# A change to a kernel

A Trainium2 kernel in raw Bass. Each change is traced through the code before it is run; then its result is given, and at the end why.

## The inputs

From the reference program:

~~~python
D_MODEL = 1024
BATCH = 1
SEQ = 256
DEPTH = 2
GRID_W = 64
CTX_LEN = 256
N_MIXERS = 3
EPS = 1e-6
ROPE_BASE = 10000.0
Q_BLOCK = 128
N_MOD = 6
MLA_HEADS = 8
MLA_NOPE = 128
MLA_ROPE = 64
MLA_V = 128
MLA_Q_RANK = 384
MLA_KV_RANK = 256
HG_HEADS = 8
HG_DK = D_MODEL // HG_HEADS
HG_DV = D_MODEL // HG_HEADS
HG_CHUNK = 64
DF_HEADS = 8
DF_DQK = D_MODEL // (2 * DF_HEADS)
DF_DV = 2 * DF_DQK
D_FF = -(-(8 * D_MODEL) // (3 * 256)) * 256
N_MLA = (DEPTH + N_MIXERS - 1) // N_MIXERS
N_HG = (DEPTH + N_MIXERS - 2) // N_MIXERS
N_DF = DEPTH // N_MIXERS
A_HEADS = 8
A_KV_HEADS = 2
A_GROUP = A_HEADS // A_KV_HEADS
A_HEAD_DIM = 64
A_WIDTH = A_HEADS * A_HEAD_DIM
A_KV_WIDTH = A_KV_HEADS * A_HEAD_DIM
A_SCALE = A_HEAD_DIM ** -0.5
ROPE_THETA = 10000.0
ROPE_FREQS = A_HEAD_DIM // 4
B_GROUPS = 4
B_WIDTH = D_MODEL // 2
B_GROUP_DIM = B_WIDTH // B_GROUPS
POOL_WINDOWS = (2, 4, 8, 16)
EVEN_IN = A_WIDTH + 2 * A_KV_WIDTH + B_WIDTH
EVEN_OUT = A_WIDTH + B_WIDTH
C_HEADS = 16
def setup_inputs(seed=0):
    out = dict(first_inputs(seed))
    for name, value in second_inputs(seed + 1).items():
        if name != "x":
            out[name + "_2"] = value
    return out
def setup_inputs(seed=0):
    import zlib
    import numpy as np
    out = dict(_drawn_inputs(seed))
    spreads = {}
    factors = {'norm1_w': 4.713,
     'norm2_w': 5.658,
     'mla_q_norm_w': 8.0,
     'mla_kv_norm_w': 8.0,
     'mla_qn_w': 8.0,
     'mla_qr_w': 8.0,
     'mla_kn_w': 8.0,
     'mla_kr_w': 8.0,
     'hg_o_norm_w': 25.567,
     'a_q_gain_2': 64.0,
     'a_k_gain_2': 63.711,
     'na_rel_bias_2': 27.593,
     'moe_b_group_2': 64.0,
     'moe_b_expert_2': 58.384,
     'ctx_2': 4.573,
     'c_ctx_2': 5.497,
     'ada_b_2': 8.0,
     'norm_mix_g_2': 6.349,
     'norm_ffn_g_2': 8.0,
     'pool_w_2': 4.028,
     'pool_scale_2': 8.0,
     'odd_w_in_2': 3.927,
     'odd_w_out_2': 3.906,
     'moe_w_group_2': 6.681,
     'moe_w_expert_2': 6.608,
     'moe_w1_2': 6.276,
     'moe_w3_2': 5.834,
     'moe_w2_2': 5.814}
    for name, (base, spread) in spreads.items():
        noise = np.random.default_rng([zlib.crc32(name.encode()), seed]).standard_normal(out[name].shape)
        drawn = base * np.exp(spread * noise) if base else spread * noise
        out[name] = jnp.asarray(drawn.astype(out[name].dtype))
    for name, factor in factors.items():
        out[name] = (out[name] * factor).astype(out[name].dtype)
    return out
~~~

## The kernel

This version passes the check below. Parts that the changes do not touch are left out, as marked.

~~~python
import math
import numpy as np
import concourse.bass as bass
from concourse import mybir
F32 = mybir.dt.float32
I32 = mybir.dt.int32
ALU = mybir.AluOpType
ACT = mybir.ActivationFunctionType
AX = mybir.AxisListType
P = 128
D = 1024
KD = D // P
S = 256
T = 2 * S
NT = T // P
GRID = 64
FF = 2816
FB = FF // P
# ... lines 19 to 25 left out
NG, EPG, DE = 4, 8, 512
NE = NG * EPG
NR = NG + NE
CAP = 64
EPS = 1e-6
LEVELS = 8
SLOTS = 6
# ... lines 33 to 43 left out
    at, out = 0, {}
# ... lines 45 to 96 left out
    put("slot", np.tile(np.arange(CAP), (P, 1)))
    put("prior", np.tile(np.arange(EPG, 0, -1), (P, 1)))
    put("rounds", np.tile(np.arange(8) * CAP, (P, 1)))
# ... lines 100 to 102 left out
class Signal:
    def __init__(self, nc, name):
        self.sem = nc.alloc_semaphore(name)
        self.base = FIRST
    def at(self, n):
        return n + self.base
    def passed(self, n):
        self.base += n
# ... lines 111 to 117 left out
def build(nc, io, out, upto=99):
    act_, dve_, pe_ = nc.scalar, nc.vector, nc.tensor
    def sb(name, shape, dtype=F32):
        return nc.alloc_sbuf_tensor(name, shape, dtype)
    X = sb("X", [P, KD, T])
    A = sb("A", [P, KD, T])
    RING = sb("RING", [P, SLOTS, SLOT])
    BIG = sb("BIG", [P, FB * T])
    WORK = sb("WORK", [P, KD * T])
# ... lines 127 to 135 left out
    PB = nc.alloc_psum_tensor("PB", [P, 8, T], F32)
    def con(name):
        return CST[:, CON[name][0]:CON[name][1]]
# ... lines 139 to 141 left out
    IDENT, ONES, PAIR, TURN, TRI = (con(n) for n in ("ident", "ones", "pair", "turn", "tri"))
    COS, SIN = con("cos"), con("sin")
    signals = {}
    def sig(name):
        if name not in signals:
            signals[name] = Signal(nc, name)
        return signals[name]
    loaded = [sig(f"loaded{s}") for s in range(SLOTS)]
    used = [sig(f"used{s}") for s in range(SLOTS)]
    for name in ("inputs_in", "stored", "dve_step", "act_step", "squared", "summed", "rooted", "normed",
                 "rotated", "roped", "mod_summed", "silu_made", "h_made", "drained", "projected",
                 "scored", "peaked", "exped", "shared", "flipped", "turned", "weighted", "carried",
                 "staged", "gated", "forgot", "logged", "summed_up", "decayed", "spread", "levelled",
                 "levels_ready", "kx_flipped", "kx_copied", "state_made", "state_copied", "products",
                 "attended", "read_out", "biased", "bias_in", "pooled", "pool_copied", "mixed",
# ... lines 157 to 163 stand in the diff
    def rows(w, a, b):
        return w[:, a:b].rearrange("(k p) n -> p k n", p=P)
    def passed(**counts):
        for name, n in counts.items():
            signals[name].passed(n)
    def half(w):
        return slice(w * S, (w + 1) * S)
    with nc.Block() as block:
        @block.sync
        def _(sp):
            for s in signals.values():
                sp.sem_inc(s.sem, FIRST)
    with nc.Block() as block:
        @block.sync
        def _(sp):
            for dst, name in ((CS, "cvec"), (V, "vecs"), (CST, "consts")):
                flat = dst[:] if len(dst.shape) == 2 else dst[:].rearrange("p a b c -> p (a b c)")
                sp.dma_start(flat, io[name]).then_inc(sig("inputs_in").sem, 16)
            for w, name in enumerate(("xT", "ctxT")):
                sp.dma_start(X[:, :, half(w)], io[name].rearrange("(k p) t -> p k t", p=P)) \
                    .then_inc(sig("inputs_in").sem, 16)
        @block.scalar
        def _(act):
            act.wait_ge(sig("inputs_in").sem, sig("inputs_in").at(5 * 16))
            act_.activation(CS[:], CS[:], ACT.Silu).then_inc(sig("staged").sem, 1)
    passed(inputs_in=80, staged=1)
    def modulations():
# ... lines 191 to 193 left out
        with nc.Block() as block:
            @block.sync
            def _(sp):
                for n, (_, w) in enumerate(layers):
                    cut = w.rearrange("(a k p) (n c) -> p n a k c", a=2, p=P, c=T)
                    with sp.Fori(0, turns) as i:
                        for s in range(SLOTS):
                            sp.wait_ge(used[s].sem, used[s].at(turns * n + i))
                            sp.dma_start(tile(s, 4, T), cut[:, chunks * i + s // 2, s % 2]).then_inc(loaded[s].sem, 16)
            @block.tensor
            def _(pe):
                for n, (b, _) in enumerate(layers):
                    with pe.Fori(0, turns) as i:
                        turn = turns * n + i
                        def multiply(j):
                            for a in range(2):
                                s = 2 * j + a
                                pe.wait_ge(loaded[s].sem, loaded[s].at(16 * (turn + 1)))
                                for k in range(4):
                                    last = pe_.matmul(PB[32 * k:32 * k + 32, 1 + j, :], CS[:, b, 4 * a + k, :],
                                                      tile(s, 4, T)[:, k, :], start=a == 0, stop=a == 1)
                                last.then_inc(used[s].sem, 1)
                        def turn_over(j):
# ... lines 217 to 221 left out
                            last.then_inc(sig("mod_flipped").sem, 1)
# ... lines 223 to 229 left out
            def _(act):
                for n in range(len(layers)):
                    with act.Fori(0, turns) as i:
                        turn = turns * n + i
                        for j in range(chunks):
                            act.wait_ge(used[2 * j + 1].sem, used[2 * j + 1].at(turn + 1))
                            act.wait_ge(sig("mod_flipped").sem, sig("mod_flipped").at(chunks * (turn - 1) + j + 1))
                            act_.activation(ROW[:, j, :], PB[:, 1 + j, :], ACT.Copy).then_inc(sig("drained").sem, 1)
            @block.vector
            def _(dve):
                dve.wait_ge(sig("mod_flipped").sem, sig("mod_flipped").at(4 * turns * chunks))
                bias = vec("ada_b").unsqueeze(2).broadcast_to([P, 192, 2])
                dve_.tensor_tensor(MODS[:].rearrange("p l n w -> p (l n) w"),
                                   PB[:, 0, 0:384].rearrange("p (n w) -> p n w", w=2), bias, ALU.add) \
                    .then_inc(sig("mod_summed").sem, 1)
# ... lines 245 to 247 left out
        passed(mod_summed=1, mod_flipped=4 * turns * chunks, drained=4 * turns * chunks)
    def piece(layer, i, k, w):
        return MODS[:, layer, KD * i + k, w:w + 1]
    def act_squares(items, n):
        j = 0
        for src, _, _, _, _, _, r in items:
# ... lines 254 to 261 left out
        for src, _, _, total, ones, _, r in items:
# ... lines 263 to 270 left out
        for j, (src, _, _, total, _, width, r) in enumerate(items):
# ... lines 272 to 274 left out
    def dve_norms(dve, items, n):
# ... lines 276 to 279 left out
        last.then_inc(sig("inverted").sem, 1)
        dve.wait_ge(sig("inverted").sem, sig("inverted").at(n + 1))
        for j, (src, dst, gains, _, _, _, r) in enumerate(items):
# ... lines 283 to 286 left out
        last.then_inc(sig("normed").sem, 1)
    def pe_turns(pe, items, norm, n):
        pe.wait_ge(sig("normed").sem, sig("normed").at(norm + 1))
# ... lines 290 to 301 left out
    def modulated_norm(gain, layer, shift, scale, t):
        items = [([X[:, k, 0:t] for k in range(KD)], None, None, PB[:, 0, 0:t], ONES, D, P)]
        streams = t // S
        with nc.Block() as block:
            @block.scalar
            def _(act):
                act_squares(items, 0)
                act_roots(act, items, 0)
                for w in range(1, streams):
                    for k in range(KD):
                        act.wait_ge(sig("spread").sem, sig("spread").at(k + 1))
                        act_.activation(A[:, k, half(w)], A[:, k, half(w)], ACT.Identity,
                                        bias=piece(layer, shift, k, w), scale=GAIN[:, w, k:k + 1])
            @block.tensor
            def _(pe):
                pe_sums(pe, items, 0)
            @block.vector
            def _(dve):
# ... lines 320 to 334 left out
                last.then_inc(sig("normed").sem, 1)
        passed(squared=1, summed=1, rooted=1, dve_step=2, spread=KD, normed=1)
    def add_product(w, nk, src, layer, gate, t):
        n = nk // 2
        pairs = (n - 2) // 2
        cut = w.rearrange("(n k p) c -> n p k c", k=2, p=P)
        tail = list(range(1 + 2 * pairs, n))
        with nc.Block() as block:
            @block.sync
            def _(sp):
                def load(s, i, turn):
                    sp.wait_ge(used[s].sem, used[s].at(turn))
                    sp.dma_start(tile(s, 2, D), cut[i]).then_inc(loaded[s].sem, 16)
# ... lines 348 to 354 left out
            def _(pe):
                def multiply(s, i, turn, first, final):
                    pe.wait_ge(loaded[s].sem, loaded[s].at(16 * (turn + 1)))
                    for r in range(2):
                        for m in range(KD):
                            last = pe_.matmul(PB[:, m, 0:t], tile(s, 2, D)[:, r, m * P:(m + 1) * P],
                                              src(2 * i + r), start=first and r == 0, stop=final and r == 1)
                    last.then_inc(used[s].sem, 1)
# ... lines 363 to 369 left out
            def _(dve):
# ... lines 371 to 377 left out
                last.then_inc(sig("added").sem, 1)
# ... lines 379 to 382 left out
        passed(added=1)
    def feed_forward(w1, w3, w2, layer, t):
        hidden = BIG[:, 0:FB * T].rearrange("p (n t) -> p n t", t=T)
        turns = FB // 2
        with nc.Block() as block:
            @block.sync
            def _(sp):
                cuts = [w.rearrange("(k p) (n c) -> p n k c", p=P, c=P) for w in (w1, w3)]
                with sp.Fori(0, turns) as i:
                    for s in range(2):
                        sp.wait_ge(used[s].sem, used[s].at(i))
                        for j, cut in enumerate(cuts):
                            sp.dma_start(tile(s, KD, P, j * KD * P), cut[:, 2 * i + s]).then_inc(loaded[s].sem, 16)
            @block.tensor
            def _(pe):
                with pe.Fori(0, turns) as i:
                    for s in range(2):
                        pe.wait_ge(loaded[s].sem, loaded[s].at(32 * (i + 1)))
# ... lines 401 to 407 left out
            def _(act):
                with act.Fori(0, turns) as i:
                    for s in range(2):
                        act.wait_ge(used[s].sem, used[s].at(i + 1))
                        act.wait_ge(sig("h_made").sem, sig("h_made").at(2 * i + s - 1))
                        act_.activation(SIL[:, s, 0:t], PB[:, 2 * s, 0:t], ACT.Silu).then_inc(sig("silu_made").sem, 1)
            @block.vector
            def _(dve):
                with dve.Fori(0, turns) as i:
                    for s in range(2):
                        dve.wait_ge(sig("silu_made").sem, sig("silu_made").at(2 * i + s + 1))
                        dve_.tensor_tensor(hidden[:, 2 * i + s, 0:t], PB[:, 2 * s + 1, 0:t], SIL[:, s, 0:t],
                                           ALU.mult).then_inc(sig("h_made").sem, 1)
# ... lines 421 to 423 left out
        passed(silu_made=FB, h_made=FB)
# ... lines 425 to 428 left out
            def _(sp):
                sp.dma_start(out.rearrange("(k p) t -> p k t", p=P), x).then_inc(sig("stored").sem, 16)
                sp.wait_ge(sig("stored").sem, sig("stored").at(16))
        passed(stored=16)
# ... lines 433 to 437 left out
    def own(at, k, n=T):
# ... lines 439 to 442 left out
    def pe_attend(pe, n, tiles, pairs, values, r):
# ... lines 444 to 455 left out
        pe.wait_ge(sig("turned").sem, sig("turned").at(n + 1))
# ... lines 457 to 474 left out
    def act_attend(act, n, tiles, scale, scores, r, dst):
# ... lines 476 to 484 left out
        last.then_inc(sig("turned").sem, 1)
        act.wait_ge(sig("weighted").sem, sig("weighted").at(n + 1))
        act_.activation(dst, PB[r, 0, 0:tiles * P], ACT.Copy).then_inc(sig("carried").sem, 1)
# ... lines 488 to 490 left out
    def mla(gate_layer):
# ... lines 492 to 509 left out
        with nc.Block() as block:
            @block.gpsimd
            def _(pool):
                nc.gpsimd.memset(QRT[ROPE:P], 0.0).then_inc(sig("cleared").sem, 1)
            @block.sync
            def _(sp):
                for s in range(3):
                    sp.dma_start(tile(s, KD, widths[s]), rows(w_in, s * S, s * S + widths[s])) \
                        .then_inc(loaded[s].sem, 16)
                cq = w_uq.rearrange("(k p) (h n) -> p h k n", p=P, n=dims)
                ckv = w_ukv.rearrange("(k p) (h n) -> p h k n", p=P, n=2 * P)
                with sp.Fori(0, HEADS) as h:
                    sp.wait_ge(used[0].sem, used[0].at(h + 1))
                    sp.dma_start(tile(0, 3, dims), cq[:, h]).then_inc(loaded[0].sem, 16)
                    sp.dma_start(tile(0, 2, 2 * P, 3 * dims), ckv[:, h]).then_inc(loaded[0].sem, 16)
# ... lines 525 to 536 left out
                pe.wait_ge(sig("normed").sem, sig("normed").at(1))
# ... lines 538 to 540 left out
                pe.wait_ge(sig("cleared").sem, sig("cleared").at(1))
# ... lines 542 to 565 left out
                act.wait_ge(sig("normed").sem, sig("normed").at(1))
# ... lines 567 to 593 left out
        passed(cleared=1, squared=HEADS + 2, summed=HEADS + 2, rooted=HEADS + 2, inverted=HEADS + 2, normed=HEADS + 2, rotated=HEADS + 1,
               roped=HEADS + 1, dve_step=1 + each * HEADS, **{n: HEADS for n in ATTEND})
        add_product(io["mla_w_o"][0], KD, lambda i: OT[:, i, :], gate_layer, 2, T)
    def even_mixer(layer):
# ... lines 598 to 607 left out
        with nc.Block() as block:
            @block.sync
            def _(sp):
                for s, c in ((1, 2 * S), (2, 3 * S), (3, 4 * S)):
                    sp.dma_start(tile(s, KD, S), rows(w_in, c, c + S)).then_inc(loaded[s].sem, 16)
                for g in range(2):
                    sp.wait_ge(used[0].sem, used[0].at(g))
                    sp.dma_start(tile(0, KD, S), rows(w_in, g * S, (g + 1) * S)).then_inc(loaded[0].sem, 16)
                sp.wait_ge(sig("roped").sem, sig("roped").at(3))
                sp.dma_start(pool_w, io["pool_w_2"][0].rearrange("g c d -> c g d")).then_inc(sig("bias_in").sem, 16)
            @block.tensor
            def _(pe):
                pe.wait_ge(loaded[1].sem, loaded[1].at(16))
# ... lines 621 to 634 left out
                for s in (2, 3):
                    pe.wait_ge(loaded[s].sem, loaded[s].at(16))
# ... lines 637 to 643 left out
                for g in range(2):
                    pe.wait_ge(loaded[0].sem, loaded[0].at(16 * (g + 1)))
# ... lines 646 to 677 left out
            def _(act):
# ... lines 679 to 682 left out
                for s in (2, 3):
                    act.wait_ge(used[s].sem, used[s].at(1))
                    act_.activation(U[:, :, (s - 2) * S:(s - 1) * S],
                                    PB[:, 2 * s - 4:2 * s - 2, :].rearrange("p a (b c) -> p (a b) c", b=2),
                                    ACT.Copy).then_inc(sig("drained").sem, 1)
# ... lines 688 to 695 left out
                for g in range(4):
                    act.wait_ge(sig("pooled").sem, sig("pooled").at(g + 1))
                    act_.activation(MIX[:, g % 2, :], PB[:, g % 2, :], ACT.Copy).then_inc(sig("pool_copied").sem, 1)
# ... lines 699 to 717 left out
        passed(squared=3, summed=3, rooted=3, inverted=3, normed=3, rotated=3, roped=3, drained=2, bias_in=16, pooled=4,
               pool_copied=4, projected=4, mixed=4, dve_step=3 + 2 * 8, **{n: 8 for n in ATTEND})
        add_product(io["even_w_out_2"][0], KD, lambda i: OT[:, i, :], layer, 2, T)
    def odd_mixer(layer):
# ... lines 722 to 728 left out
        with nc.Block() as block:
            @block.sync
            def _(sp):
                with sp.Fori(0, KD) as m:
                    sp.wait_ge(used[0].sem, used[0].at(m))
                    for j in range(2):
                        sp.dma_start(tile(0, KD, P, j * D), parts[j][:, m]).then_inc(loaded[0].sem, 16)
                    sp.wait_ge(used[1].sem, used[1].at(m))
                    sp.dma_start(tile(1, KD, P), parts[2][:, m]).then_inc(loaded[1].sem, 16)
# ... lines 738 to 740 left out
            def _(pe):
                with pe.Fori(0, KD) as m:
                    pe.wait_ge(sig("carried").sem, sig("carried").at(2 * m))
                    pe.wait_ge(loaded[0].sem, loaded[0].at(32 * (m + 1)))
# ... lines 745 to 750 left out
                    pe.wait_ge(loaded[1].sem, loaded[1].at(16 * (m + 1)))
# ... lines 752 to 798 left out
        passed(biased=2 * KD, bias_in=16 * KD, staged=KD, act_step=2 * KD, dve_step=each * KD,
               **{n: 2 * KD for n in ATTEND})
        add_product(io["odd_w_out_2"][0], KD, lambda i: OT[:, i, 0:S], layer, 2, S)
    def hgrn2(layer):
        OTH = BIG[:, 0:KD * S].rearrange("p (k t) -> p k t", t=S)
        at = [KD * S]
        def take(k, n):
            a = BIG[:, at[0]:at[0] + k * n]
            at[0] += k * n
            return a if k == 1 else a.rearrange("p (k n) -> p k n", k=k)
# ... lines 809 to 823 left out
        with nc.Block() as block:
            @block.sync
            def _(sp):
                with sp.Fori(0, HEADS) as h:
                    for s, parts in ((0, (0, 1)), (1, (2, 3)), (2, (4,))):
                        sp.wait_ge(used[s].sem, used[s].at(h))
                        for j, i in enumerate(parts):
                            sp.dma_start(tile(s, KD, P, j * D), w_in[:, i, h]).then_inc(loaded[s].sem, 16)
            @block.tensor
            def _(pe):
# ... lines 834 to 837 left out
                with pe.Fori(0, HEADS) as h:
                    pe.wait_ge(sig("read_out").sem, sig("read_out").at(h))
                    pe.wait_ge(loaded[0].sem, loaded[0].at(32 * (h + 1)))
                    by_feature(PB[:, 0, 0:S], tile(0, KD, P), S)
                    by_feature(PB[:, 1, :], tile(0, KD, P, D), T).then_inc(used[0].sem, 1)
                    pe.wait_ge(loaded[1].sem, loaded[1].at(32 * (h + 1)))
# ... lines 844 to 849 left out
                    pe.wait_ge(loaded[2].sem, loaded[2].at(16 * (h + 1)))
# ... lines 851 to 880 left out
            def _(act):
                act.wait_ge(sig("act_step").sem, sig("act_step").at(1))
                act_.activation(SMALL[:, 0:2 * KD], LBD, ACT.Sigmoid)
                act_.activation(SMALL[:, 2 * KD:4 * KD], LBD, ACT.Sigmoid, scale=-1.0).then_inc(sig("staged").sem, 1)
                with act.Fori(0, HEADS) as h:
# ... lines 886 to 891 left out
                    act_.activation(KK, z, ACT.Sigmoid, scale=-1.0).then_inc(sig("gated").sem, 1)
                    act.wait_ge(sig("forgot").sem, sig("forgot").at(h + 1))
                    act_.activation(LF, LF, ACT.Ln).then_inc(sig("logged").sem, 1)
                    for d in range(2):
# ... lines 896 to 901 left out
                        act_.activation(EX[:, S:T], CUM[:, S:T], ACT.Exp, **ctx).then_inc(sig("exped").sem, 1)
                        act.wait_ge(sig("levelled").sem, sig("levelled").at(n + 1))
                        act_.activation(LV, LV, ACT.Abs).then_inc(sig("absed").sem, 1)
                        act.wait_ge(sig("absed").sem, sig("absed").at(n + 1))
                        act_.activation(LV, LV, ACT.Exp, scale=-1.0).then_inc(sig("group_exped").sem, 1)
                        act.wait_ge(sig("kx_flipped").sem, sig("kx_flipped").at(n + 1))
                        act_.activation(KXT.rearrange(flat), PB[:, 4, 0:S], ACT.Copy).then_inc(sig("kx_copied").sem, 1)
                        act.wait_ge(sig("state_made").sem, sig("state_made").at(n + 1))
                        act_.activation(ST[:, d, :], PB[:, 4, S:S + P], ACT.Copy).then_inc(sig("state_copied").sem, 1)
# ... lines 911 to 914 left out
            def _(dve):
# ... lines 916 to 918 left out
                dve_.memset(ROOT[:, 2, :], 1.0).then_inc(sig("added").sem, 1)
                dve.wait_ge(sig("added").sem, sig("added").at(1))
                with dve.Fori(0, HEADS) as h:
# ... lines 922 to 930 left out
                    for d in range(2):
# ... lines 932 to 951 left out
                        dve_.tensor_tensor(QI[:, d, :], QS, EX[:, 0:S], ALU.mult).then_inc(sig("decayed").sem, 1)
                        dve.wait_ge(sig("group_exped").sem, sig("group_exped").at(n + 1))
# ... lines 954 to 968 left out
                    dve.wait_ge(sig("normed").sem, sig("normed").at(h + 1))
                    dve_.tensor_tensor(OTH[:, h, :], EX[:, 0:S], SG, ALU.mult).then_inc(sig("read_out").sem, 1)
                    assert chain.n == each, chain.n
        for s in range(3):
            used[s].passed(HEADS)
            loaded[s].passed((32, 32, 16)[s] * HEADS)
        n = HEADS
        passed(read_out=n, decayed=2 * n, kx_flipped=2 * n, kx_copied=2 * n, state_made=2 * n, levels_ready=2 * n,
               products=2 * n, state_copied=2 * n, attended=2 * n, summed_up=n, summed=n, act_step=1, staged=1,
               gated=n, forgot=n, logged=n, spread=2 * n, exped=2 * n, levelled=2 * n, group_exped=2 * n, squared=n,
               rooted=n, inverted=n, added=1, normed=n, routed=2 * n, absed=2 * n, dve_step=n * each)
        add_product(io["hg_w_o"][0], KD, lambda i: OTH[:, i, :], layer, 2, S)
    def experts(layer, moe, t):
# ... lines 982 to 996 stand in the diff
        free = [2 * NT * P]
        def small(*shape):
            n = int(np.prod(shape))
            a = WORK[:, free[0]:free[0] + n]
            free[0] += n
            if len(shape) == 2:
                return a.rearrange("p (a b) -> p a b", a=shape[0])
            if len(shape) == 3:
                return a.rearrange("p (a b c) -> p a b c", a=shape[0], b=shape[1])
            return a
# ... lines 1007 to 1016 stand in the diff
            return x.broadcast_to([P, nt, n])
        with nc.Block() as block:
            @block.sync
            def _(sp):
                sp.dma_start(W36, io["router"][moe].rearrange("(k p) n -> p k n", p=P)).then_inc(sig("bias_in").sem, 16)
            @block.tensor
            def _(pe):
                pe.wait_ge(sig("bias_in").sem, sig("bias_in").at(16))
                for a in range(nt):
# ... lines 1026 to 1041 left out
                for b in range(nt):
                    last = pe_.matmul(PB[:, 1, NT * NE:(NT + 1) * NE], ONES, MEM[:, b].rearrange("p a b -> p (a b)"),
                                      start=b == 0, stop=b == nt - 1)
                last.then_inc(sig("ranked").sem, 1)
            @block.scalar
            def _(act):
                for a in range(nt):
                    act.wait_ge(sig("token_flipped").sem, sig("token_flipped").at(a + 1))
                    act_.activation(ATK[:, a, :], PB[:, 2 + 2 * (a % 2):4 + 2 * (a % 2), :].rearrange("p a b -> p (a b)"),
                                    ACT.Copy).then_inc(sig("token_copied").sem, 1)
                act.wait_ge(sig("peaked").sem, sig("peaked").at(1))
# ... lines 1053 to 1061 stand in the diff
                dve.wait_ge(sig("projected").sem, sig("projected").at(1))
                bias = vec("moe_b", moe * NR, (moe + 1) * NR).unsqueeze(1).broadcast_to([P, nt, NR])
                c(dve_.tensor_tensor(LG, PB[:, 0, 0:nt * NR].rearrange("p (a n) -> p a n", a=nt), bias, ALU.add))
                G, L = LG[:, :, 0:NG], LG[:, :, NG:NR].rearrange("p a (g e) -> p a g e", g=NG)
                prior = con("prior").unsqueeze(1).broadcast_to([P, nt, EPG])
                def first_of(src, top, dst, n):
                    c(dve_.tensor_reduce(top, src, AX.X, ALU.max))
                    c(dve_.tensor_tensor(PI[:, :, 0:n], src, across(top, n), ALU.is_equal))
                    c(dve_.tensor_tensor(PI[:, :, 0:n], PI[:, :, 0:n], prior[:, :, 0:n], ALU.mult))
                    c(dve_.tensor_reduce(GS[:, :, 0:1], PI[:, :, 0:n], AX.X, ALU.max))
                    c(dve_.tensor_tensor(dst, PI[:, :, 0:n], across(GS[:, :, 0:1], n), ALU.is_equal))
                first_of(G, M1, G1, NG)
                dve_.tensor_tensor(EXPO, G, across(M1, NG), ALU.subtract).then_inc(sig("peaked").sem, 1)
                dve.wait_ge(sig("group_exped").sem, sig("group_exped").at(1))
# ... lines 1076 to 1083 left out
                dve_.tensor_tensor(E2, M2, M1, ALU.subtract).then_inc(sig("picked").sem, 1)
                dve.wait_ge(sig("second_exped").sem, sig("second_exped").at(1))
# ... lines 1086 to 1092 left out
                c(dve_.tensor_tensor(O1, O1, O2, ALU.add))
                for g in range(NG):
                    dve_.tensor_tensor(WT[:, :, g, :], LE, across(G1[:, :, g:g + 1], EPG), ALU.mult)
                    last = dve_.tensor_tensor(MEM[:, :, g, :], O1, across(G1[:, :, g:g + 1], EPG), ALU.mult)
                last.then_inc(sig("routed").sem, 1)
                dve.wait_ge(sig("routed").sem, sig("routed").at(1))
                flat = MEM.rearrange("p a g e -> p a (g e)")
                c(dve_.tensor_scalar(WIDE, MEM, -FAR, FAR, ALU.mult, ALU.add))
                dve.wait_ge(sig("ranked").sem, sig("ranked").at(1))
                c(dve_.tensor_reduce(CNT, PB[:, 1, NT * NE:(NT + 1) * NE], AX.X, ALU.max))
# ... lines 1103 to 1120 stand in the diff
                    for j in range(2):
# ... lines 1122 to 1218 stand in the diff
                for s in counted:
                    sp.sem_clear(s.sem)
                    sp.sem_inc(s.sem, FIRST)
        for s in counted:
            s.base = FIRST
    def new_context():
        with nc.Block() as block:
            @block.sync
            def _(sp):
                sp.dma_start(X[:, :, half(1)], io["ctxT_2"].rearrange("(k p) t -> p k t", p=P)) \
                    .then_inc(sig("inputs_in").sem, 16)
                sp.wait_ge(sig("inputs_in").sem, sig("inputs_in").at(16))
        passed(inputs_in=16)
# ... lines 1232 to 1236 left out
            def _(act):
                act_squares(items, 0)
                act_roots(act, items, 0)
            @block.tensor
            def _(pe):
                pe_sums(pe, items, 0)
            @block.vector
            def _(dve):
                dve_norms(dve, items, 0)
        passed(squared=1, summed=1, rooted=1, normed=1, inverted=1)
# ... lines 1247 to 1266 left out
def layouts(i):
# ... lines 1268 to 1282 left out
    pair = [np.stack([i["c"][0], i["c_ctx"]]), np.stack([i["c_2"][0], i["c_ctx_2"]])]
# ... lines 1284 to 1301 left out
def kernel(**inputs):
# ... lines 1303 to 1306 left out
    io = {n: nc.dram_tensor(n, a.shape, mybir.dt.from_np(a.dtype), kind="ExternalInput").ap()
# ... lines 1308 to 1312 left out
~~~

## The check

Each version is built for the chip and then run in the instruction-level simulator with its race detector on. The run must end, and the outputs must be finite and agree with the reference within bounds. A version can fail by a data race, a semaphore race, a deadlock, NaN or inf, wrong values, a read of memory that it has not written, or a refusal by the build. The simulator fills memory that was never written with NaN and refuses most reads of bytes that still belong to an earlier tile.

## Change 1, to the kernel above

~~~diff
--- before.py
+++ after.py
@@ -157,7 +157,8 @@
                  "token_flipped", "token_copied", "routed", "group_exped", "second_exped", "ranked",
                  "rank_in", "picked", "gathered", "gather_copied", "expert_silu", "expert_h",
                  "slots_out", "pick_flipped", "pick_copied", "scattered", "added", "rounds_in",
-                 "cleared", "absed", "mod_flipped", "inverted"):
+                 "cleared", "absed", "mod_flipped", "inverted",
+                 "xg_flipped", "xg_copied", "h_flipped", "h_copied", "y_copied", "weighed"):
         sig(name)
     def tile(s, k, n, at=0):
         return RING[:, s, at:at + k * n].rearrange("p (k n) -> p k n", k=k)
@@ -982,15 +983,17 @@
         nt, streams = t // P, t // S
         ATK = BIG[:, 0:NT * D].rearrange("p (a n) -> p a n", a=NT)
         o = NT * D
-        Y = BIG[:, o:o + KD * T].rearrange("p (k t) -> p k t", t=T)
-        o += KD * T
-        XG = BIG[:, o:o + KD * CAP].rearrange("p (k c) -> p k c", c=CAP)
-        HB = BIG[:, o + T:o + T + S].rearrange("p (k c) -> p k c", c=CAP)
-        SH = BIG[:, o + T + S:o + 2 * T]
-        Y2 = BIG[:, o + 2 * T:o + 4 * T]
-        SWT = BIG[:, o + 4 * T:o + 5 * T]
-        o += 5 * T
-        assert o <= FB * T
+        def take(n):
+            nonlocal o
+            o += n
+            assert o <= FB * T
+            return BIG[:, o - n:o]
+        XGS = take(D)
+        XGT = take(2 * D).rearrange("p (b k c) -> p b k c", b=2, k=KD)
+        HS = take(2 * DE).rearrange("p (j n) -> p j n", j=2)
+        HB = take(8 * CAP).rearrange("p (j k c) -> p j k c", j=2, k=4)
+        Y2 = take(D)
+        SWT = take(T)
         SEL = WORK[:, 0:NT * P].rearrange("p (a c) -> p a c", a=NT)
         SELW = WORK[:, NT * P:2 * NT * P].rearrange("p (a c) -> p a c", a=NT)
         W36 = SIL[:].rearrange("p a b -> p (a b)")[:, 0:KD * NR].rearrange("p (k n) -> p k n", n=NR)
@@ -1007,10 +1010,10 @@
         LG, GS, G1, GW = small(nt, NR), small(nt, NG), small(nt, NG), small(nt, 1)
         M1, M2, E2 = small(nt, 1), small(nt, 1), small(nt, 1)
         PI, LE, LE2, O1, O2 = small(nt, EPG), small(nt, EPG), small(nt, EPG), small(nt, EPG), small(nt, EPG)
-        WIDE, MEM, WT, RK = small(nt, NG, EPG), small(nt, NG, EPG), small(nt, NG, EPG), small(nt, NE)
+        WIDE, MEM, WT, RK = small(nt, NG, EPG), small(nt, NG, EPG), small(nt, NG, EPG), small(nt, NE + 4)
         CNT, NRF = small(1), small(8)
         EXPO = small(nt, NG)
-        router_steps = 33
+        router_steps = 34
         def wide(x, shape, axis):
             return x.unsqueeze(axis).broadcast_to([P] + shape)
         def across(x, n):
@@ -1053,9 +1056,6 @@
                 act_.activation(EXPO, EXPO, ACT.Exp).then_inc(sig("group_exped").sem, 1)
                 act.wait_ge(sig("picked").sem, sig("picked").at(1))
                 act_.activation(E2, E2, ACT.Exp).then_inc(sig("second_exped").sem, 1)
-            @block.gpsimd
-            def _(pool):
-                nc.gpsimd.memset(Y, 0.0).then_inc(sig("cleared").sem, 1)
             @block.vector
             def _(dve):
                 c = Chain(dve, sig("dve_step"))
@@ -1103,18 +1103,27 @@
                 c(dve_.tensor_scalar(NRF, con("rounds"), CNT, None, ALU.is_lt))
                 c(dve_.tensor_reduce(CNT, NRF, AX.X, ALU.add))
                 dve_.tensor_copy(ROUNDS[:], CNT[0:1])
-                dve_.tensor_tensor(RK, PB[:, 1, 0:nt * NE].rearrange("p (a n) -> p a n", a=nt),
-                                   WIDE.rearrange("p a g e -> p a (g e)"), ALU.add).then_inc(sig("rank_in").sem, 1)
+                c(dve_.tensor_tensor(RK[:, :, 0:NE], PB[:, 1, 0:nt * NE].rearrange("p (a n) -> p a n", a=nt),
+                                     WIDE.rearrange("p a g e -> p a (g e)"), ALU.add))
+                dve_.tensor_scalar(RK[:, :, NE:NE + 4], RK[:, :, 0:4], -float(CAP), None, ALU.add) \
+                    .then_inc(sig("rank_in").sem, 1)
                 assert c.n == router_steps, c.n
         passed(bias_in=16, projected=1, token_flipped=nt, token_copied=nt, routed=1, ranked=1, peaked=1,
-               group_exped=1, picked=1, second_exped=1, cleared=1, dve_step=router_steps, rank_in=1)
-        w1, w3 = (io[n][moe].rearrange("e (k p) (m c) -> e p m k c", p=P, c=S) for n in ("moe_w1_2", "moe_w3_2"))
-        w2 = io["moe_w2_2"][moe].rearrange("e (m k p) c -> e p m k c", k=2, p=P)
+               group_exped=1, picked=1, second_exped=1, dve_step=router_steps, rank_in=1)
+        w1, w3 = (io[n][moe].rearrange("e (a k p) c -> e p a k c", a=2, p=P) for n in ("moe_w1_2", "moe_w3_2"))
+        w2 = io["moe_w2_2"][moe].rearrange("e (a k p) c -> e p a k c", k=2, p=P)
         WTF = WT.rearrange("p a g e -> p a (g e)")
         pairs = NE // 2
         with nc.Block() as block:
             def rounds(eng):
                 return eng.value_load(ROUNDS[0:1, 0:1], min_val=1, max_val=t // CAP)
+            def slots_of(j):
+                return slice(j * CAP, (j + 1) * CAP)
+            @block.gpsimd
+            def _(pool):
+                nc.gpsimd.memset(A[:], 0.0).then_inc(sig("cleared").sem, 1)
+                nc.gpsimd.memset(Y2, 0.0).then_inc(sig("cleared").sem, 1)
+                nc.gpsimd.memset(SWT, 0.0).then_inc(sig("cleared").sem, 1)
             @block.sync
             def _(sp):
                 with sp.Fori(0, rounds(sp)) as r, sp.Fori(0, pairs) as i:
@@ -1122,97 +1131,172 @@
                         n = 2 * (pairs * r + i) + j
                         for s, src in enumerate((w1, w3, w1, w3, w2, w2)):
                             sp.wait_ge(used[s].sem, used[s].at(n))
-                            dst = tile(s, KD, S) if s < 4 else tile(s, 2, D)
+                            dst = tile(s, 4, T) if s < 4 else tile(s, 2, D)
                             sp.dma_start(dst, src[2 * i + j, :, s // 2 if s < 4 else s - 4]).then_inc(loaded[s].sem, 16)
             @block.tensor
             def _(pe):
-                with pe.Fori(0, rounds(pe)) as r, pe.Fori(0, pairs) as i:
-                    pair = pairs * r + i
-                    for j in range(2):
-                        n = 2 * pair + j
-                        q = slice(j * CAP, (j + 1) * CAP)
-                        pe.wait_ge(sig("picked").sem, sig("picked").at(n + 1))
-                        for k in range(KD):
-                            for a in range(nt):
-                                last = pe_.matmul(PB[:, 0, k * CAP:(k + 1) * CAP], ATK[:, a, k * P:(k + 1) * P],
-                                                  SEL[:, a, q], start=a == 0, stop=a == nt - 1)
-                        last.then_inc(sig("gathered").sem, 1)
-                        pe.wait_ge(sig("gather_copied").sem, sig("gather_copied").at(n + 1))
-                        for s in range(4):
+                def gather(g):
+                    pe.wait_ge(sig("picked").sem, sig("picked").at(g + 1))
+                    for a in range(nt):
+                        for m in range(2):
+                            last = pe_.matmul(PB[:, 4 + m, :], SEL[:, a, :], ATK[:, a, m * T:(m + 1) * T],
+                                              start=a == 0, stop=a == nt - 1)
+                    last.then_inc(sig("gathered").sem, 1)
+                def turn_gathered(g):
+                    pe.wait_ge(sig("gather_copied").sem, sig("gather_copied").at(g + 1))
+                    for k in range(KD):
+                        last = pe_.transpose(PB[:, 4 + k // 4, (k % 4) * P:(k % 4 + 1) * P], XGS[:, k * P:(k + 1) * P],
+                                             IDENT)
+                    last.then_inc(sig("xg_flipped").sem, 1)
+                def hidden(n, j, b):
+                    pe.wait_ge(sig("expert_h").sem, sig("expert_h").at(n))
+                    for k in range(KD):
+                        for m in range(2):
+                            s = 2 * (k // 4) + m
+                            if k % 4 == 0:
+                                pe.wait_ge(loaded[s].sem, loaded[s].at(16 * (n + 1)))
+                            last = pe_.matmul(PB[m * CAP:(m + 1) * CAP, 0, :], XGT[:, b, k, slots_of(j)],
+                                              tile(s, 4, T)[:, k % 4, :], start=k == 0, stop=k == KD - 1)
+                            if k % 4 == 3:
+                                last.then_inc(used[s].sem, 1)
+                def turn_hidden(n, j):
+                    pe.wait_ge(sig("expert_h").sem, sig("expert_h").at(n + 1))
+                    for k in range(4):
+                        last = pe_.transpose(PB[:, 1, k * P:(k + 1) * P], HS[:, j, k * P:(k + 1) * P], IDENT)
+                    last.then_inc(sig("h_flipped").sem, 1)
+                def outputs(n, j):
+                    pe.wait_ge(sig("h_copied").sem, sig("h_copied").at(n + 1))
+                    pe.wait_ge(sig("y_copied").sem, sig("y_copied").at(n))
+                    for k in range(4):
+                        s = 4 + k // 2
+                        if k % 2 == 0:
                             pe.wait_ge(loaded[s].sem, loaded[s].at(16 * (n + 1)))
-                            for m in range(2):
-                                c = (2 * (s // 2) + m) * CAP
-                                for k in range(KD):
-                                    last = pe_.matmul(PB[:, 1 + s % 2, c:c + CAP], tile(s, KD, S)[:, k, m * P:(m + 1) * P],
-                                                      XG[:, k, :], start=k == 0, stop=k == KD - 1)
+                        for m in range(2):
+                            last = pe_.matmul(PB[m * CAP:(m + 1) * CAP, 2, :], HB[:, j, k, :],
+                                              tile(s, 2, D)[:, k % 2, m * T:(m + 1) * T], start=k == 0, stop=k == 3)
+                        if k % 2:
                             last.then_inc(used[s].sem, 1)
-                        pe.wait_ge(sig("expert_h").sem, sig("expert_h").at(n + 1))
-                        for k in range(4):
-                            s = 4 + k // 2
-                            if k % 2 == 0:
-                                pe.wait_ge(loaded[s].sem, loaded[s].at(16 * (n + 1)))
-                            for m in range(2):
-                                last = pe_.matmul(PB[q, 3 + m, :], HB[:, k, :],
-                                                  tile(s, 2, D)[:, k % 2, m * T:(m + 1) * T], start=k == 0, stop=k == 3)
-                            if k % 2:
-                                last.then_inc(used[s].sem, 1)
-                    for a in range(nt):
-                        last = pe_.transpose(PB[:, 5, a * P:(a + 1) * P], SELW[:, a, :], IDENT)
-                    last.then_inc(sig("pick_flipped").sem, 1)
-                    pe.wait_ge(sig("pick_copied").sem, sig("pick_copied").at(pair + 1))
+                def scatter(g):
+                    pe.wait_ge(sig("y_copied").sem, sig("y_copied").at(2 * g))
+                    pe.wait_ge(sig("pick_copied").sem, sig("pick_copied").at(g))
                     for m in range(KD):
-                        pe.wait_ge(sig("added").sem, sig("added").at(KD * pair + m - 1))
+                        pe.wait_ge(sig("added").sem, sig("added").at(KD * g + m - 1))
                         pe_.matmul(PB[:, 6 + m % 2, 0:t], Y2[:, m * P:(m + 1) * P], SWT[:, 0:t], start=True, stop=True) \
                             .then_inc(sig("scattered").sem, 1)
+                pe.wait_ge(sig("cleared").sem, sig("cleared").at(3))
+                gather(0)
+                turn_gathered(0)
+                every = rounds(pe)
+                with pe.Fori(0, every) as r, pe.Fori(0, pairs // 2) as i:
+                    for b in range(2):
+                        g = pairs * r + 2 * i + b
+                        pe.wait_ge(sig("xg_copied").sem, sig("xg_copied").at(g + 1))
+                        hidden(2 * g, 0, b)
+                        scatter(g)
+                        turn_hidden(2 * g, 0)
+                        gather(g + 1)
+                        outputs(2 * g, 0)
+                        hidden(2 * g + 1, 1, b)
+                        turn_gathered(g + 1)
+                        pe.wait_ge(sig("weighed").sem, sig("weighed").at(g + 1))
+                        for a in range(nt):
+                            last = pe_.transpose(PB[:, 3, a * P:(a + 1) * P], SELW[:, a, :], IDENT)
+                        last.then_inc(sig("pick_flipped").sem, 1)
+                        turn_hidden(2 * g + 1, 1)
+                        outputs(2 * g + 1, 1)
+                scatter(every * pairs)
             @block.scalar
             def _(act):
-                with act.Fori(0, rounds(act)) as r, act.Fori(0, pairs) as i:
-                    pair = pairs * r + i
-                    for j in range(2):
-                        n = 2 * pair + j
-                        q = slice(j * CAP, (j + 1) * CAP)
-                        act.wait_ge(sig("gathered").sem, sig("gathered").at(n + 1))
-                        act_.activation(XG.rearrange("p a b -> p (a b)"), PB[:, 0, :], ACT.Copy) \
-                            .then_inc(sig("gather_copied").sem, 1)
-                        act.wait_ge(used[3].sem, used[3].at(n + 1))
-                        act_.activation(SH, PB[:, 1, 0:4 * CAP], ACT.Silu).then_inc(sig("expert_silu").sem, 1)
-                        act.wait_ge(used[5].sem, used[5].at(n + 1))
-                        act_.activation(Y2[q], PB[q, 3:5, :].rearrange("p a b -> p (a b)"), ACT.Copy)
-                    act.wait_ge(sig("pick_flipped").sem, sig("pick_flipped").at(pair + 1))
-                    act_.activation(SWT[:, 0:t], PB[:, 5, 0:t], ACT.Copy).then_inc(sig("pick_copied").sem, 1)
+                def gathered(g, b):
+                    act.wait_ge(sig("gathered").sem, sig("gathered").at(g + 1))
+                    act_.activation(XGS, PB[:, 4:6, :].rearrange("p a b -> p (a b)"), ACT.Copy) \
+                        .then_inc(sig("gather_copied").sem, 1)
+                def turned(g, b):
+                    act.wait_ge(sig("xg_flipped").sem, sig("xg_flipped").at(g + 1))
+                    act_.activation(XGT[:, b].rearrange("p k c -> p (k c)"), PB[:, 4:6, :].rearrange("p a b -> p (a b)"),
+                                    ACT.Copy).then_inc(sig("xg_copied").sem, 1)
+                def silu(n, j):
+                    act.wait_ge(used[3].sem, used[3].at(n + 1))
+                    act_.activation(HS[CAP:P, j, :], PB[0:CAP, 0, :], ACT.Silu).then_inc(sig("expert_silu").sem, 1)
+                def h_turned(n, j):
+                    act.wait_ge(sig("h_flipped").sem, sig("h_flipped").at(n + 1))
+                    act_.activation(HB[:, j], PB[:, 1, :].rearrange("p (k c) -> p k c", k=4)[:, :, 0:CAP], ACT.Copy) \
+                        .then_inc(sig("h_copied").sem, 1)
+                def y_out(n, j):
+                    act.wait_ge(used[5].sem, used[5].at(n + 1))
+                    for m in range(2):
+                        last = act_.activation(Y2[slots_of(j), m * T:(m + 1) * T], PB[m * CAP:(m + 1) * CAP, 2, :],
+                                               ACT.Copy)
+                    last.then_inc(sig("y_copied").sem, 1)
+                gathered(0, 0)
+                turned(0, 0)
+                with act.Fori(0, rounds(act)) as r, act.Fori(0, pairs // 2) as i:
+                    for b in range(2):
+                        g = pairs * r + 2 * i + b
+                        silu(2 * g, 0)
+                        h_turned(2 * g, 0)
+                        gathered(g + 1, 1 - b)
+                        y_out(2 * g, 0)
+                        silu(2 * g + 1, 1)
+                        turned(g + 1, 1 - b)
+                        act.wait_ge(sig("pick_flipped").sem, sig("pick_flipped").at(g + 1))
+                        act_.activation(SWT[:, 0:t], PB[:, 3, 0:t], ACT.Copy).then_inc(sig("pick_copied").sem, 1)
+                        h_turned(2 * g + 1, 1)
+                        y_out(2 * g + 1, 1)
             @block.vector
             def _(dve):
-                with dve.Fori(0, rounds(dve)) as r:
-                    with dve.Fori(0, pairs) as i:
-                        pair = pairs * r + i
-                        for j in range(2):
-                            n = 2 * pair + j
-                            q = slice(j * CAP, (j + 1) * CAP)
-                            dve.wait_ge(sig("pick_flipped").sem, sig("pick_flipped").at(pair))
-                            for a in range(nt):
-                                e = bass.ds(2 * i + j, 1)
-                                dve_.tensor_scalar(SEL[:, a, q], con("slot"), RK[:, a, e], None, ALU.is_equal)
-                                last = dve_.tensor_scalar(SELW[:, a, q], con("slot"), RK[:, a, e], WTF[:, a, e],
-                                                          ALU.is_equal, ALU.mult)
-                            last.then_inc(sig("picked").sem, 1)
-                            dve.wait_ge(sig("expert_silu").sem, sig("expert_silu").at(n + 1))
-                            dve_.tensor_tensor(HB.rearrange("p a b -> p (a b)"), PB[:, 2, 0:4 * CAP], SH, ALU.mult) \
-                                .then_inc(sig("expert_h").sem, 1)
-                        for m in range(KD):
-                            dve.wait_ge(sig("scattered").sem, sig("scattered").at(KD * pair + m + 1))
-                            dve_.tensor_tensor(Y[:, m, 0:t], Y[:, m, 0:t], PB[:, 6 + m % 2, 0:t], ALU.add) \
-                                .then_inc(sig("added").sem, 1)
+                def pick(p):
+                    for j in range(2):
+                        for a in range(nt):
+                            last = dve_.tensor_scalar(SEL[:, a, slots_of(j)], con("slot"),
+                                                      RK[:, a, bass.ds(2 * p + j, 1)], None, ALU.is_equal)
+                    last.then_inc(sig("picked").sem, 1)
+                def multiply(n, j):
+                    dve.wait_ge(sig("expert_silu").sem, sig("expert_silu").at(n + 1))
+                    dve_.tensor_tensor(HS[0:CAP, j, :], HS[CAP:P, j, :], PB[CAP:P, 0, :], ALU.mult) \
+                        .then_inc(sig("expert_h").sem, 1)
+                def add(g):
+                    for m in range(KD):
+                        dve.wait_ge(sig("scattered").sem, sig("scattered").at(KD * g + m + 1))
+                        dve_.tensor_tensor(A[:, m, 0:t], A[:, m, 0:t], PB[:, 6 + m % 2, 0:t], ALU.add) \
+                            .then_inc(sig("added").sem, 1)
+                dve.wait_ge(sig("cleared").sem, sig("cleared").at(3))
+                pick(0)
+                dve.wait_ge(sig("gathered").sem, sig("gathered").at(1))
+                pick(1)
+                every = rounds(dve)
+                with dve.Fori(0, every) as r:
+                    with dve.Fori(0, pairs // 2) as i:
+                        for b in range(2):
+                            p = 2 * i + b
+                            g = pairs * r + p
+                            multiply(2 * g, 0)
+                            add(g)
+                            dve.wait_ge(sig("pick_flipped").sem, sig("pick_flipped").at(g))
+                            for j in range(2):
+                                e = bass.ds(2 * p + j, 1)
+                                for a in range(nt):
+                                    last = dve_.tensor_scalar(SELW[:, a, slots_of(j)], con("slot"), RK[:, a, e],
+                                                              WTF[:, a, e], ALU.is_equal, ALU.mult)
+                            last.then_inc(sig("weighed").sem, 1)
+                            multiply(2 * g + 1, 1)
+                            dve.wait_ge(sig("gathered").sem, sig("gathered").at(g + 2))
+                            pick(p + 2)
                     dve_.tensor_scalar(RK, RK, -float(CAP), None, ALU.add).then_inc(sig("rank_in").sem, 1)
                     dve.wait_ge(sig("rank_in").sem, sig("rank_in").at(r + 1))
+                add(every * pairs)
+                dve.wait_ge(sig("added").sem, sig("added").at(every * (pairs * KD) + KD))
                 for m in range(KD):
                     for c in range(streams):
                         last = dve_.scalar_tensor_tensor(
-                            out=X[:, m, half(c)], in0=Y[:, m, half(c)], scalar=piece(2 + moe, 5, m, c),
+                            out=X[:, m, half(c)], in0=A[:, m, half(c)], scalar=piece(2 + moe, 5, m, c),
                             in1=X[:, m, half(c)], op0=ALU.mult, op1=ALU.add)
                 last.then_inc(sig("normed").sem, 1)
-        passed(normed=1)
-        counted = used + loaded + [sig(n) for n in ("picked", "gathered", "gather_copied", "expert_silu", "expert_h",
-                                                    "pick_flipped", "pick_copied", "scattered", "added", "rank_in")]
+        passed(normed=1, cleared=3)
+        counted = used + loaded + [sig(n) for n in ("picked", "gathered", "gather_copied", "xg_flipped", "xg_copied",
+                                                    "expert_silu", "expert_h", "h_flipped", "h_copied", "y_copied",
+                                                    "weighed", "pick_flipped", "pick_copied", "scattered", "added",
+                                                    "rank_in")]
         with nc.Block() as block:
             @block.sync
             def _(sp):
~~~

### Trace

1. Hunks in order.
- Signals: adds xg_flipped, xg_copied, h_flipped, h_copied, y_copied, weighed.
- BIG layout: Y, XG, SH go; XGS, XGT (two buffers), HS, HB, Y2, SWT come.
- RK widens to NE+4; router_steps becomes 34.
- The router block's memset of Y goes, with its cleared count.
- RK's add is chained; columns 32..35 get RK[0:4] − 64.
- w1 and w3 are cut as halves of k, `tile(s, 4, T)`; gpsimd clears A, Y2, SWT.
- PE, ACT, DVE are rewritten as a pipeline: bank 0 hidden, 1 h flip, 2 outputs, 3 pick flip, 4–5 gather and flip, 6–7 scatter. A accumulates.
- `passed(cleared=3)`; the new signals join `counted`.

2. Space. BIG holds 22·512 = 11264 words. Used: 4096+1024+2048+1024+512+1024+512 = 10240, under the assert. Slots still take 2048 words. One added `c(...)` makes 33 into 34.

3. Operand legality. `HS[0:CAP] = HS[CAP:P] * PB[CAP:P, 0]` has one SBUF and one PSUM input, both from partition 64. The Trainium skill's "VectorE: DVE Perf Modes" states that the back end compares the start partitions of SBUF inputs; only one exists here. ACT copies that move 64 partitions between 0 and 64 (`silu`, `y_out`) are new; the Trainium skill does not say whether these are refused, so a build risk stays open. Matmul outputs start at partition 0 or 64, at most 512 columns wide. The two groups in bank 0 and in bank 2 occupy quadrants 0–1 and 2–3, so neither `start` clears the other's bits.

4. First reads. `turn_hidden` transposes all 128 rows of `HS[:, j]`: rows 64.. come from silu, rows 0..63 from multiply, and expert_h n+1 follows expert_silu n+1. `scatter(0)` reads Y2 and SWT after `cleared` 3. `add(0)` reads A after the same count on DVE. The memset of A sits in a later block than the router's reads. `pick(p + 2)` at p=15 reads RK columns 34, 35; p=14 reads 32, 33, which hold the next round's ranks. Every read has a writer.

5. Counts and deadlock, g=0. DVE pick(0) gives picked 1; gather(0), gathered(0), turn_gathered(0), turned(0) chain to xg_copied 1. hidden(0) needs expert_h 0. scatter(0): m=2 needs added 1; DVE reaches add(0) after multiply(0), which needs silu(0), which needs used[3] 1 from hidden(0). No cycle. gather(1) needs picked 2 from the prologue. gather(2) at g=1 needs picked 3, from pick(2) after gathered 2. Last trip, one round: gather(16) needs picked 17, given at g=14; `scatter(16)` needs y_copied 32, pick_copied 16; the final wait is 128+8 = 136 adds, from 17 calls of add. All are reachable.

6. PSUM banks.
- Bank 0: hidden(n) waits expert_h n, so multiply(n−1) and its silu are done.
- Bank 1: turn_hidden(n+1) follows outputs(n), which waited h_copied n+1.
- Bank 2: outputs(n) waits y_copied n.
- Bank 3: the flip at g follows scatter(g), which waited pick_copied g.
- Banks 4–5: gather(g+1) follows xg_copied g+1; turn_gathered waits gather_copied.
- Banks 6–7: m waits added 8g+m−1, the add of m−2.
Each overwrite has its reader's signal ahead of it.

7. SBUF reuse. SEL: pick(p+2) waits gathered g+2. SELW waits pick_flipped g. XGS: gathered(g+1) follows turn_gathered(g) in PE order; the Trainium skill's "PSUM — Partial Sum Buffer" states that matmuls complete in program order. XGT[1−b] is rewritten after xg_flipped g+2, issued after hidden(2g−1). HS[:, j] silu waits used[3], from a hidden later than turn_hidden(n−2). Y2: y_out(2g) waits used[5] 2g+1, after scatter(g). SWT waits pick_flipped g+1, after scatter(g). These hold.

8. `y_out` increments only on its second copy, and `pick` only on its last op. That follows the queue's FIFO order, and the two copies write disjoint columns. Closed for readers on PE.

9. End of round, RK. `dve_.tensor_scalar(RK, RK, -float(CAP), ...)` rewrites all 36 columns in place. Its neighbour before it is now `pick(p + 2)` with p=15, which reads `RK[:, a, 34]` and `RK[:, a, 35]` as pointer scalars. Does anything order these reads before the write? pick ends with `then_inc(picked)`, but DVE never waits on `picked`, and no wait stands between the two. In the old code the last RK reads were followed by `wait_ge(expert_silu, n + 1)`, which descends from picked n+1 through PE and ACT, so the write was ordered by a semaphore chain. That chain is gone. The picked count of pick(17) is 18, and no engine ever waits for 18 in a one-round run. Earlier reads are covered: pick(16) at g=14 by gathered 17 (gather(16) waited picked 17); the SELW reads at g=15 by weighed 16, though the DVE waits that follow, expert_silu 32 and gathered 17, come from hidden(31) and gather(16), both issued before PE's weighed wait, so those reads of columns 30, 31 are uncovered as well. The pair is a write after read on one engine. The Trainium skill's "VectorE: DVE Perf Modes" measures only same-engine read-after-write as unsafe and gives no guarantee for this direction. The round loop runs at least once, so the pair occurs on every run.

10. How the passing code treats such pairs. `first_of` chains every step, all of them true dependences. `dve_.tensor_copy(ROUNDS[:], CNT[0:1])` follows a chained reduce. In feed_forward SIL's rewrite is guarded across engines. In the printed passing lines no same-engine overwrite of just-read bytes stands without a semaphore chain, so nothing there excuses step 9.

11. Remaining same-engine pairs. A[:, m] in add(g+1) reads add(g)'s writes: scattered 8(g+1)+m+1 comes after PE's wait for added 8(g+1)+m−1, which is at least 8g+7. For m=0..6 that covers the add of (g, m), count 8g+m+1; for m=7 the wait is 8g+14, also enough. RK's extra columns read after a chained write. The next round's reads wait rank_in r+1. multiply's write to HS[0:64, j] follows expert_silu, after turn_hidden(n−2).

12. Values. Gather gives slots × features; the flip gives features × 128 slots, matching `XGT (k c)`. s = 2(k//4)+m picks w1 for m=0, w3 for m=1, half k//4. Y2 rows by j, columns by m. scatter(g) applies pair g−1, with zeros at g=0. The arithmetic agrees.

13. Weighing. Counts, banks, first reads and values close. The one unordered pair is the in-place RK update against the pointer-scalar reads of pick(17) and the last SELW writes, with no semaphore between them, met at the end of round 0 of the first expert layer. Whether the detector flags a same-engine write after read is uncertain; the partition-shifting copies leave a smaller build risk. The forecast is a data race on RK.

Verdict before the run: it fails with a data race (chance of passing: 42 in 100).

### Result

The version failed with a data race.

~~~text
RaceCondition: Single-core race (core 0)
WRITE(WORK) without proper synchronization with prior op READ(WORK) which is DVE instruction #1353, but this WRITE is only synchronized with DVE instructions through #1350.
Prior Instruction I-5383 : DVE TensorScalarPtr out=[dt.float32@WORK_set+512:[[4096, 128], [1, 64]]] in=[dt.float32@CST_set+6016:[[6099, 128], [1, 64]], dt.float32@WORK_set:R[DVE_tmp_5390][[4096, 128], [1, 1]], dt.float32@WORK_set:R[DVE_tmp_5396][[4096, 128], [1, 1]]] op0=AluOpType.is_equal reverse0=False op1=AluOpType.mult reverse1=False apply_transpose=False is_tensor_scalar_addr=False is_scalar_tensor_tensor=False is_tensor_tensor_scan=False negate_second_output=False 
Current Instruction I-5558 : DVE TensorScalarPtr out=[dt.float32@WORK_set+1760:[[4096, 128], [1, 144]]] in=[dt.float32@WORK_set+1760:[[4096, 128], [1, 144]], -64] op0=AluOpType.add reverse0=False op1=AluOpType.bypass reverse1=False apply_transpose=False is_tensor_scalar_addr=False is_scalar_tensor_tensor=False is_tensor_tensor_scan=False negate_second_output=False  update:S[rank_in]++1
~~~

## Trying a fix

Step 9 found it. READ #1353 is the first `SELW` operation (`WORK_set+512`), reading `RK` column 30; the WRITE at `WORK_set+1760` updates `RK`. Coverage through #1350 ends before `add`'s last two operations. Waiting for `picked` at `pairs * r + pairs + 2` covers both `SELW` and `pick` reads.

~~~diff
--- before.py
+++ after.py
@@ -1283,4 +1283,5 @@
                             dve.wait_ge(sig("gathered").sem, sig("gathered").at(g + 2))
                             pick(p + 2)
+                    dve.wait_ge(sig("picked").sem, sig("picked").at(pairs * r + pairs + 2))
                     dve_.tensor_scalar(RK, RK, -float(CAP), None, ALU.add).then_inc(sig("rank_in").sem, 1)
                     dve.wait_ge(sig("rank_in").sem, sig("rank_in").at(r + 1))
~~~

The prologue gives two picks and each round gives `pairs` more, so the count is 18 after round 0 and is reached by DVE's own last `pick`; no deadlock follows. That completion comes after every earlier DVE read in the queue, `SELW` included. No space or counter total changes. What remains is a fault hidden behind the first, in a later round, the final adds or the second expert layer; the recounted signals show none, so passing is likely. Chance of passing: 87 in 100.

The patched version passed the check.

The run confirms that one wait on `picked` orders both the `pick(17)` reads and the earlier `SELW` reads before the `RK` update, in the simulator; the patched version was not run on a chip. The patch cures the fault. For the `SELW` reads, and for every read of `pick(17)` but the last, it rests on DVE completing in queue order, because only the last operation of `pick` increments `picked`.

## Why change 1 failed

The deciding rule comes from the message: with no drain between them, a DVE write needs a semaphore path from earlier DVE reads of the same bytes, and queue order alone does not count. The same update stands in the passing kernel, where the `expert_silu` n+1 wait descended from `picked` n+1 and covered the reads.

Harm on a chip is unsettled: the Trainium skill's "VectorE: DVE Perf Modes" measures only same-engine read-after-write as unsafe.

The trace in hindsight. Step 9 decided it: it found the lost `picked` chain and both uncovered sets of `RK` reads. The message names the `SELW` read, which the trace listed second to `pick(17)`. Step 9 first counts these reads as covered by `weighed` 16 and takes that back in the same sentence; only the second half is right. Step 13 is wrong to set the `RK` update against `SELW` writes: the conflict is with the `RK` columns that those operations read. The result settles that the detector flags a same-engine write after read. The patched version keeps the partition-shifting ACT copies of step 3, so the build accepts them. Steps 2, 10 and 11 rested on the left-out body of `Chain`. Step 8 took queue order as completion order for `pick` and `y_out`; the patched version keeps both and leans on the same order for the `SELW` reads, which settles the simulator only.

To carry over. When a pipelining rewrite moves readers of a buffer later in an engine's loop, check that every overwrite of that buffer on the same engine, in place or not, still follows an explicit drain of that engine, or a wait that descends from an increment on each reader or on a later compute instruction of that engine.
